# A change to a kernel

A Trainium2 kernel in raw Bass. Each change is traced through the code before it is run; then its result is given, and at the end why.

## The inputs

From the reference program:

~~~python
D_MODEL = 2048
BATCH = 1
SEQ = 512
DEPTH = 1
CHUNK = 64
HEAD_DIM = 64
EPS = 1e-6
MASK_VALUE = -1e30
A_Q_HEADS = 16
A_KV_HEADS = 4
A_GROUP = A_Q_HEADS // A_KV_HEADS
A_WINDOW = 128
A_WINDOW_CHUNKS = A_WINDOW // CHUNK
ROPE_THETA = 500000.0
ROT_DIM = HEAD_DIM // 4
B_HEADS = 16
B_LEFT_CHUNKS = 8
B_BAND = (B_LEFT_CHUNKS + 1) * CHUNK
REL_MIN = -(CHUNK - 1)
REL_MAX = 256
N_REL = REL_MAX - REL_MIN + 1
A_Q_W = A_Q_HEADS * HEAD_DIM
A_KV_W = A_KV_HEADS * HEAD_DIM
B_W = B_HEADS * HEAD_DIM
IN_W = A_Q_W + 2 * A_KV_W + 3 * B_W + 2 * D_MODEL
PEER_HEADS = 8
PEER_KEYS = 128
PEER_EXPERTS = PEER_KEYS * PEER_KEYS
PEER_QDIM = 256
PEER_HALF = PEER_QDIM // 2
PEER_TOPK = 16
TOKEN_BLOCK = 128
kernel_name = "hybrid_swa_sink_chunkrel_peer"
_drawn_inputs = setup_inputs
def setup_inputs(seed: int = 0) -> dict:
    key = jax.random.key(seed)
    ks = jax.random.split(key, 20)
    f32 = jnp.float32
    nrm = lambda k, shape, sc: jax.random.normal(k, shape, f32) * sc
    L = DEPTH
    return {
        'x': nrm(ks[0], (BATCH, SEQ, D_MODEL), 1.0),
        'norm1_gain': 1.0 + nrm(ks[1], (L, D_MODEL), 0.02),
        'w_in': nrm(ks[2], (L, D_MODEL, IN_W), D_MODEL ** -0.5),
        'b_gate': nrm(ks[3], (L, 2 * D_MODEL), 0.02),
        'q_norm_a': 1.0 + nrm(ks[4], (L, HEAD_DIM), 0.02),
        'k_norm_a': 1.0 + nrm(ks[5], (L, HEAD_DIM), 0.02),
        'attn_sinks': nrm(ks[6], (L, A_Q_HEADS), 0.5),
        'q_norm_b': 1.0 + nrm(ks[7], (L, HEAD_DIM), 0.02),
        'k_norm_b': 1.0 + nrm(ks[8], (L, HEAD_DIM), 0.02),
        'rel_bias': nrm(ks[9], (L, B_HEADS, N_REL), 0.1),
        'w_branch_a': nrm(ks[10], (L, A_Q_W, D_MODEL), A_Q_W ** -0.5),
        'w_branch_b': nrm(ks[11], (L, B_W, D_MODEL), B_W ** -0.5),
        'w_out': nrm(ks[12], (L, D_MODEL, D_MODEL), D_MODEL ** -0.5),
        'norm2_gain': 1.0 + nrm(ks[13], (L, D_MODEL), 0.02),
        'peer_w_query': nrm(ks[14], (L, D_MODEL, PEER_HEADS * PEER_QDIM), D_MODEL ** -0.5),
        'peer_sub_keys1': nrm(ks[15], (L, PEER_HEADS, PEER_KEYS, PEER_HALF), PEER_HALF ** -0.5),
        'peer_sub_keys2': nrm(ks[16], (L, PEER_HEADS, PEER_KEYS, PEER_HALF), PEER_HALF ** -0.5),
        'peer_down': nrm(ks[17], (L, PEER_EXPERTS, D_MODEL), D_MODEL ** -0.5),
        'peer_up': nrm(ks[18], (L, PEER_EXPERTS, D_MODEL), PEER_HEADS ** -0.5),
    }
def setup_inputs(seed=0):
    import zlib
    import numpy as np
    out = dict(_drawn_inputs(seed))
    spreads = {}
    factors = {'norm1_gain': 4.901,
     'b_gate': 8.0,
     'q_norm_a': 8.0,
     'k_norm_a': 7.778,
     'attn_sinks': 8.0,
     'q_norm_b': 8.0,
     'k_norm_b': 8.0,
     'rel_bias': 3.658,
     'norm2_gain': 8.0}
    for name, (base, spread) in spreads.items():
        noise = np.random.default_rng([zlib.crc32(name.encode()), seed]).standard_normal(out[name].shape)
        drawn = base * np.exp(spread * noise) if base else spread * noise
        out[name] = __import__('jax').numpy.asarray(drawn.astype(out[name].dtype))
    for name, factor in factors.items():
        out[name] = (out[name] * factor).astype(out[name].dtype)
    return out
~~~

## The kernel

This version passes the check below. Parts that the changes do not touch are left out, as marked.

~~~python
import numpy as np
import concourse.bass as bass
from concourse import mybir
from contextlib import ExitStack
D = 2048
S = 512
P = 128
CT = D // P
TT = S // P
HD = 64
EPS = 1e-6
A_PAIRS = 8
# ... lines 13 to 18 left out
EXPERT_TILES = 128
GROUPS = EXPERT_TILES // 4
# ... lines 21 to 29 left out
N_BLOCKS = B_UP + 4 * GROUPS
XT = 40
TD = S - P - XT
SPARSE = TT - 1
SPT = P + XT
COPIES = P // XT
# ... lines 36 to 47 left out
EARLY_PAIRS = 6 * TOPK
FIRST_ROWS = 24
FIRST_USED = [5, 9, 11, 14, 18, 21]
TURN_X = PAIRS
DOT_X = TURN_X + 1
ADD_X = DOT_X + NX
ADD_3 = ADD_X + NX
N_ITEMS = ADD_3 + PAIRS
T_ROWS, DOT_TILES, ADD_TILES = T_GATES + 2, 101, 125
T_ACT = T_ROWS + DOT_TILES
ITEM_HALF = [2 * T_ROWS + (i - FIRST_ROWS) * 2 * DOT_TILES // (ADD_X - FIRST_ROWS) if i < ADD_X
             else 2 * T_ACT + 2 + (i - ADD_X) * 2 * ADD_TILES // (N_ITEMS - ADD_X)
# ... lines 60 to 67 stand in the diff
CAND_START = [16 * 0] + [16 + 8 * k for k in range(3)] + [40 + 3 * k for k in range(4)] + [52 + k for k in range(8)]
N_CAND = 60
MAIN, AUX, SC, TR, YB = 0, 2, 3, 5, 7
KS, GB, PROD, SCR, SUMS, SPREAD, ROWS = 2, 2, 3, 3, 6, 7, 4
F32, F32R, U32 = mybir.dt.float32, mybir.dt.float32r, mybir.dt.uint32
ACT = mybir.ActivationFunctionType
ALU = mybir.AluOpType
AX = mybir.AxisListType.X
C_G1, C_G2, C_BG, C_QA, C_KA, C_QB, C_KB, C_SINK, C_EPS, N_COLS = 0, 16, 32, 64, 65, 66, 67, 68, 84, 85
def need(eng, sem, value):
    if not (isinstance(value, int) and value <= 0):
        eng.wait_ge(sem, value)
# ... lines 80 to 82 left out
        body(first + 1)
    elif n - first > 2:
        with eng.Fori(first + 1, n) as i:
            body(i)
def build(nc, x_t, w_stream, small, keys_t, rel_ext, consts, down_rows, up_rows, out):
    ctx = ExitStack()
    with ctx:
        sem = lambda name: ctx.enter_context(nc.semaphore(name))
        K = 1024
        BASE = 16512
        def at(name, kb, cols, dt=F32):
            return nc.alloc_sbuf_tensor_at(name, [P, cols], dt, offset=BASE + int(kb * K))
# ... lines 95 to 103 stand in the diff
        xn_hi, xn_lo = at("xn_hi", 53, CT * S, F32R), at("xn_lo", 85, CT * S, F32R)
        y_hi, y_lo = at("y_hi", 53, CT * S, F32R), at("y_lo", 85, CT * S, F32R)
        h = at("h", 53, CT * S)
        s_all = at("s_all", 149, TT * 16 * KEYS)
        gate_buf = at("gate_buf", 149, KEYS * GT)
        e_home = [("w_e0", 0), ("w_e1", 8), ("w_e2", 109), ("w_e3", 40)]
        e_raw = [at(f"{n}_raw", kb, 2048) for n, kb in e_home]
        e_lo = [at(f"{n}_lo", kb, 2048, F32R) for n, kb in e_home]
        e_hi = [at(f"w_e_hi{s}", kb, 2048, F32R) for s, kb in enumerate((16, 32, 24))]
        rows = [at(f"expert_rows{s}", 53 + 8 * s, D) for s in range(SLOTS)]
        sn_hi, sn_lo = at("sn_hi", 85, CT * TD, F32R), at("sn_lo", 117, CT * TD, F32R)
        h_dense = at("h_dense", 149, CT * TD)
        h_sparse = at("h_sparse", 129, CT * SPT)
# ... lines 117 to 121 left out
        act_hi = [[at(f"act_hi{s}_{e}", kb + 1.5 * e, W, F32R) for e in range(4)] for s, kb in enumerate((173, 85))]
        act_lo = [[at(f"act_lo{s}_{e}", kb, W, F32R) for e, kb in enumerate(homes)]
                  for s, homes in enumerate(((179, 187, 188.5, 205), (91, 92.5, 94, 95.5)))]
# ... lines 125 to 127 left out
        hn_hi, hn_lo = at("hn_hi", 85, CT * S, F32R), at("hn_lo", 117, CT * S, F32R)
        q_st, k_st, q_at, k_at = (at(n, 149 + 2 * k, S) for k, n in enumerate(["q_st", "k_st", "q_at", "k_at"]))
        v_raw, v_st, v_at = (at(n, 157 + 2 * k, S) for k, n in enumerate(["v_raw", "v_st", "v_at"]))
        g_raw = [at(f"g_raw{s}", 163 + 2 * s, S) for s in range(3)]
        sq, var, rst, newt = (at(n, 169 + 2 * k, S) for k, n in enumerate(["sq", "var", "rst", "newt"]))
# ... lines 133 to 135 left out
        bias, sc, pt = (at(n, 189 + 4 * k, 2 * S)[:, :].rearrange("p (h c) -> p h c", h=2)
                        for k, n in enumerate(["bias", "scores", "probs_t"]))
# ... lines 138 to 140 left out
        mx, negm, total, rcp = (at(n, 207 + k / 32, 2) for k, n in enumerate(["mx", "negm", "total", "rcp"]))
# ... lines 142 to 146 left out
        ss2, sq2, diag = (at(n, 181 + 2 * k, S) for k, n in enumerate(["ss2", "sq2", "diag"]))
        mean2, root2, newt2 = (at(n, 203 + k / 32, TT) for k, n in enumerate(["mean2", "root2", "newt2"]))
        keys = at("keys", 191, 16 * KEYS)
        q_sb = [at(f"q_sb{s}", 199 + 2 * s, S) for s in range(2)]
        rstd_h = at("rstd_h", 50, S)
        gel_all = [at("gel_all0", 191, 4 * W), at("gel_all1", 141, 4 * W)]
        idx3, idx3_f, acts = at("idx3", 206.75, PAIRS, U32), at("idx3_f", 207.25, PAIRS), at("acts", 198, PAIRS + NX)
        fold = at("fold", 147, XT)
        idx_2, idx_x, gate_x = at("idx_2", 197, PAIRS, U32), at("idx_x", 197.5, NX, U32), at("gate_x", 197.75, NX)
        root_3, root_x = at("root_3", 198.75, 1), at("root_x", 198.8125, 1)
        gate_3 = at("gate_3", 204.5, PAIRS)
        of_extra = slice(P - XT, P)
        i1_all, i2_all, tv_all = (at(n, 181 + 2 * k, S) for k, n in enumerate(["i1_all", "i2_all", "tv_all"]))
# ... lines 160 to 166 stand in the diff
        gel_in = [at("gel_in0", 181, 4 * W), at("gel_in1", 117, 4 * W)]
        g_exp = [at("g_exp0", 199, 4 * W), at("g_exp1", 123, 4 * W)]
        ps = ctx.enter_context(nc.psum_tensor("ps", [P, 8, 512], F32))
        v2_ps, d_ps, tk_f = ps[:, SCR, 0:64], ps[:, SCR, 64:128], ps[:, SCR, 128:256]
        p_f, pk, b_f = (ps[:, SCR, 256 + 64 * k:320 + 64 * k] for k in range(3))
        top_s, top_u, top_1 = pk.bitcast(U32), ps[:, SCR, 448:512].bitcast(U32), pk.bitcast(U32)
        by_row = ps[:, ROWS:ROWS + 4, :].rearrange("p b c -> p (b c)")
        bias_skew = nc.dram_tensor("bias_skew", [16, P * 640], F32).ap()
        gate_dram = nc.dram_tensor("gate_dram", [N_GATE, P, S], F32).ap()
        gel_dram = nc.dram_tensor("gel_dram", [GROUPS, P, 4 * W], F32).ap()
        h_dense_dram = nc.dram_tensor("h_dense_dram", [4, P, 4 * TD], F32).ap()
        h_sparse_dram = nc.dram_tensor("h_sparse_dram", [P, CT * SPT], F32).ap()
        hn_x_dram = nc.dram_tensor("hn_x_dram", [P, D], F32).ap()
        g_dram = nc.dram_tensor("g_dram", [GATE_GROUPS, P, KEYS * GT], F32).ap()
        s_x = [sem(f"x_in{k}") for k in range(4)]
        warm = sem("scratch_cleared")
        s_cols, s_const = sem("columns_in"), sem("consts_in")
        s_ext = sem("rel_ext_spread")
        raw_in = [sem(f"raw_in{s}") for s in range(2)]
        hi_ready, lo_ready = sem("w_hi_ready"), sem("w_lo_ready")
        quarters = sem("mm_quarters")
        sq_acc, xsq, ss_mm = sem("sq_summed"), sem("x_squared"), sem("sum_over_features")
        x_log, x_guess, eps_ready = sem("x_log"), sem("x_rstd_guess"), sem("x_eps_ready")
        xhi_ready, xlo_ready = sem("x_hi_ready"), sem("x_lo_ready")
        mean_ready, v_scaled = sem("mean_square_ready"), sem("values_scaled")
        qs_ready = sem("gains_scaled")
# ... lines 193 to 198 stand in the diff
        s_qk, s_sm, s_exp, s_rcp, s_nrm = sem("scores"), sem("scores_max"), sem("exps"), sem("exps_summed"), sem("probs")
        s_tr, s_pt, s_pv, y_done = sem("probs_transposed"), sem("probs_t_sb"), sem("attended"), sem("y_done")
        bias_in = [sem(f"bias_in{s}") for s in range(2)]
        yhi_ready, ylo_ready = sem("y_hi_ready"), sem("y_lo_ready")
        gin = [sem(f"gate_loaded{s}") for s in range(4)]
        gb_ready, sig_ready, mix_done = sem("gate_biased"), sem("gate_sigmoid"), sem("mix_done")
        xh_in, h_done, ss2_done, ss2_mm, y02 = sem("x_again"), sem("h_done"), sem("h_squares"), sem("h_sum"), sem("h_root")
        diag_ready, rstd2_mm = sem("h_rstd_diagonal"), sem("h_rstd_spread")
        hhi_ready, hlo_ready, rstd_h_ready = sem("h_hi_ready"), sem("h_lo_ready"), sem("h_rstd_ready")
        h_stored, h_scaled = sem("h_stored"), sem("h_times_rstd")
        shi_ready, slo_ready, turned = sem("scaled_hi_ready"), sem("scaled_lo_ready"), sem("sparse_tokens_turned")
        down_out = sem("down_out_of_psum")
# ... lines 211 to 215 left out
        x_ready, acc_x_sb, fold_in, fold_mm = sem("extra_rows_ready"), sem("extra_sum_sb"), sem("fold_in"), sem("extra_sum_folded")
        pre3_ready, gelu3_ready = sem("sparse_pre_ready"), sem("sparse_gelu_ready")
        h_in, h3_in = sem("h_dense_in"), sem("h_sparse_in")
# ... lines 219 to 238 left out
        def keys_of(kind, i):
            return min(i + 1, 2 if kind == "A" else 4)
        def skewed(head):
            return bias_skew[head, 127:127 + P * 639].rearrange("(p c) -> p c", c=639)[:, 0:512]
        @block.sync
        def _(sp):
            def load_x(k):
                sp.dma_start(x_raw[:, 2048 * k:2048 * (k + 1)], x_t[:, 2048 * k:2048 * (k + 1)]).then_inc(s_x[k], 16)
            sp.dma_start(raw[0][:, :], w_stream[0]).then_inc(raw_in[0], 16)
            load_x(0)
            load_x(1)
# ... lines 250 to 256 stand in the diff
            sp.dma_start(sin[:, :], consts[:, 1408:1920]).then_inc(s_const, 16)
            def load(i):
                for s in range(2):
                    need(sp, hi_ready, 2 * i + s - 1)
                    need(sp, lo_ready, 2 * i + s - 1)
                    src = w_stream[2 * i + s] if isinstance(i, int) else w_stream[bass.ds(2 * i + s, 1)].rearrange("a p c -> (a p) c")
                    sp.dma_start(raw[s][:, :], src).then_inc(raw_in[s], 16)
            repeat(sp, B_DOWN // 2, load, 1)
            def load_experts(j):
                b = B_DOWN + j
                if j < 2:
                    sp.wait_ge(hi_ready, b - 1)
                    sp.wait_ge(lo_ready, b - 1)
                else:
                    sp.wait_ge(quarters, 4 * max(B_DOWN, b - 3))
                sp.dma_start(e_raw[j % 4][:, :], w_stream[b]).then_inc(expert_in[j % 4], 16)
            def copy_of_extra(r):
                sp.wait_ge(tk_done, 1)
                sp.wait_ge(idx2_ready, 1)
                first, last = NX * r, min(NX * (r + 1), PAIRS)
                to, part = slice(XT * r, XT * (r + 1)), slice(first, last)
                of_two = slice(P * (SPARSE - 1) + first, P * (SPARSE - 1) + last)
                sp.dma_start(idx_x[to, 0:last - first], idx_2[of_extra, part]).then_inc(idx_x_in, 16)
                sp.dma_start(gate_x[to, 0:last - first], tv_all[of_extra, of_two]).then_inc(gate_x_in, 16)
                sp.dma_start(root_x[to, :], root2[of_extra, SPARSE - 1:SPARSE]).then_inc(root_x_in, 16)
# ... lines 282 to 285 left out
            sp.wait_ge(h3_done, 6)
            by_chunk = lambda t: t.rearrange("p (c t) -> p c t", c=CT)
            sp.dma_start(by_chunk(out)[:, :, TD:S], by_chunk(h_sparse[:, :])).then_inc(s_out, 16)
            for f in range(CT):
                sp.wait_ge(acc_done, CT * (GROUPS - 1) + f + 1)
                sp.dma_start(out[:, S * f:S * f + TD], h_dense[:, TD * f:TD * (f + 1)]).then_inc(s_out, 16)
            sp.wait_ge(s_out, 16 * CT + 16)
        @block.gpsimd
        def _(pool):
            def split(i):
                for s in range(1 if isinstance(i, int) and i == 0 else 0, 2):
# ... lines 297 to 349 left out
        def _(act):
            def hi(base, j, i=0, per=4):
# ... lines 352 to 355 left out
                nc.scalar.activation(whi[s][:, :], raw[s][:, :], ACT.Copy).then_inc(hi_ready, 1)
            def take(b, s, dst):
                act.wait_ge(quarters, 4 * b + 4)
                nc.scalar.activation(dst, ps[:, MAIN + s, :], ACT.Copy).then_inc(tile_out, 1)
# ... lines 360 to 367 left out
            def take_v(t, dst):
                act.wait_ge(vt_ready, t + 1)
                nc.scalar.activation(dst, ps[:, AUX, :], ACT.Copy).then_inc(v_sb, 1)
            def take_gate(b, s, slot, gi, stored):
# ... lines 372 to 374 left out
                dst = gate_dram[gi] if isinstance(gi, int) else gate_dram[bass.ds(gi, 1)].rearrange("a p c -> (a p) c")
                act.dma_start(dst, g_raw[slot][:, :]).then_inc(g_out[slot], 16)
            def probs_out(kind, i, a):
# ... lines 378 to 381 left out
                nc.scalar.activation(pt[:, :, 0:n], ps[:, TR:TR + 2, 0:n], ACT.Copy).then_inc(s_pt, 1)
# ... lines 383 to 393 left out
            def probs(kind, i, a):
                n = keys_of(kind, i) * P
                act.wait_ge(s_rcp, 4 * a + i + 1)
                for hf in range(2):
                    e = nc.scalar.activation(sc[:, hf, 0:n], sc[:, hf, 0:n], ACT.Copy, scale=rcp[:, hf:hf + 1])
# ... lines 399 to 401 left out
            act.dma_start(cols[:, :], small).then_inc(s_cols, 16)
            act.wait_ge(warm, 1)
            nc.scalar.activation(sums[:, 0:1], negm[:, 0:1], ACT.Copy)
            hi(B_PRE, 0)
            act.wait_ge(s_cols, 16)
            for k in range(4):
                if k == 2:
                    hi(B_PRE, 1)
                act.wait_ge(s_x[k], 16)
                for c in range(4 * k, 4 * k + 4):
                    nc.scalar.activation(xn_hi[:, S * c:S * (c + 1)], x_raw[:, S * c:S * (c + 1)], ACT.Identity,
                                         scale=cols[:, C_G1 + c:C_G1 + c + 1]).then_inc(xhi_ready, 1)
# ... lines 414 to 420 stand in the diff
            nc.scalar.activation(rstd_x[:, :], ps[:, AUX, :], ACT.Ln, bias=cols[:, C_EPS:C_EPS + 1],
                                 scale=1.0 / D).then_inc(x_log, 1)
            act.drain()
            nc.scalar.activation(rstd_x[:, :], rstd_x[:, :], ACT.Exp, scale=-0.5).then_inc(x_guess, 1)
            square(0, k_st[:, :])
            take(1, 1, q_at[:, :])
            hi(B_PRE, 3)
            rsqrt_guess(0)
            square(1, q_at[:, :])
            take(2, 0, q_st[:, :])
            hi(B_PRE, 4)
            rsqrt_guess(1)
# ... lines 433 to 438 left out
            def spread_bias(part):
                heads = slice(4 * part, 4 * part + 4)
                act.dma_start(bias_skew[heads].rearrange("h (p c) -> h p c", c=640),
                              rel_ext[heads].rearrange("h (o c) -> h o c", o=1).to_broadcast([4, P, 640])).then_inc(s_ext, 16)
            def pair_a(i, n0):
                n, a = n0 + i, n0 - 1 + i
                b0 = B_ATT_A + 4 * (n0 - 1)
                b = b0 + 4 * i
                if not (isinstance(n, int) and n == 1):
                    take_gate(b - 1, 0, 2, 3 * n - 4, n - 2)
                hi(b0, 1, i)
                if isinstance(n, int) and n == 1:
                    take_v(1, va[1][:, :])
                exps("A", 0, a)
                probs("A", 0, a)
# ... lines 454 to 459 stand in the diff
                probs("A", 1, a)
                if isinstance(n, int):
                    spread_bias(2 * (n - 1))
                probs_out("A", 1, a)
                exps("A", 2, a)
                probs("A", 2, a)
                take_gate(b + 1, 0, 0, 3 * n - 3, n - 1)
                hi(b0, 3, i)
                rsqrt_guess(2 + n)
                probs_out("A", 2, a)
                exps("A", 3, a)
                probs("A", 3, a)
                if isinstance(n, int):
# ... lines 473 to 534 left out
            exps("B", 3, 15)
            probs("B", 3, 15)
            hi(B_EPI, 3)
            probs_out("B", 3, 15)
            for c in range(CT):
                if c == 7:
                    take_gate(B_EPI + 2, 1, 2, 31, 7)
                if c == 8:
                    hi(B_BRANCH, 1)
                act.wait_ge(quarters, 4 * (B_BRANCH - 1) + c // 4 + 1)
                act.wait_ge(y_done, c + 1)
                nc.scalar.activation(y_hi[:, S * c:S * (c + 1)], y_all[:, S * c:S * (c + 1)],
                                     ACT.Copy).then_inc(yhi_ready, 1)
            for slot, count in ((0, 16), (1, 8), (2, 8)):
                act.wait_ge(g_out[slot], 16 * count)
            def branches(i):
                act.wait_ge(ylo_ready, CT)
                need(act, mix_done, 4 * i)
                for f in range(4):
                    act.dma_start(g_in[f][:, :].rearrange("p (g t) -> p g t", g=2),
                                  gate_dram[bass.ds(8 * i + 2 * f, 2)].rearrange("g p t -> p g t")).then_inc(gin[f], 16)
                for f in range(4):
                    hi(B_BRANCH, f + 2, i)
                    act.wait_ge(gb_ready, 4 * i + f + 1)
                    nc.scalar.activation(g_in[f][:, :], g_in[f][:, :], ACT.Sigmoid).then_inc(sig_ready, 1)
            repeat(act, 4, branches)
            act.wait_ge(quarters, 4 * B_OUT)
            act.dma_start(h[:, :], x_t).then_inc(xh_in, 16)
            act.wait_ge(mix_done, 16)
            act.dma_start(keys[:, :], keys_t).then_inc(keys_in, 16)
            act.dma_start(lines, consts[:, 1920 + XT:1952 + XT]).then_inc(lines_in, 16)
            h_by_chunk = h[:, :].rearrange("p (c t) -> p c t", c=CT)
            for t in range(CT):
                hi(B_OUT, t + 2)
                act.wait_ge(h_done, t + 1)
                nc.scalar.activation(hn_hi[:, S * t:S * (t + 1)], h[:, S * t:S * (t + 1)], ACT.Identity,
# ... lines 571 to 574 left out
            act.dma_start(h_sparse_dram.rearrange("p (c t) -> p c t", c=CT), h_by_chunk[:, :, TD:S]).then_inc(h_stored, 16)
            def key_out(t):
                act.wait_ge(ks_mm, t + 1)
                for i in range(TT):
                    e = nc.scalar.activation(s_all[:, bass.ds(16 * KEYS * i + KEYS * t, KEYS)],
                                             ps[:, KS, P * i:P * (i + 1)], ACT.Copy, scale=root2[:, i:i + 1])
                e.then_inc(sall, 1)
            def query_out(t, r):
                act.wait_ge(quarters, 4 * (B_QUERY + t) + 4)
                need(act, ks_mm, t - 1)
                nc.scalar.activation(q_sb[r][:, :], ps[:, MAIN + r, :], ACT.Copy).then_inc(qsb_ready, 1)
            def queries(i):
                for f in range(4):
                    t = 4 * i + f
                    if isinstance(t, int) and t == CT - 1:
                        break
                    if isinstance(t, int) and t == 1:
                        act.wait_ge(root_ready, 1)
                    if not (isinstance(t, int) and t == 0):
                        key_out(t - 1)
                    query_out(t, f % 2)
                    if isinstance(t, int) and t == CT - 2:
# ... lines 597 to 600 left out
                    if isinstance(t, int) and t == 2:
                        act.wait_ge(x_turned, 1)
                        for c in range(4):
                            nc.scalar.activation(hn_x[0:XT, 512 * c:512 * (c + 1)], ps[0:XT, ROWS + c, :],
                                                 ACT.Copy).then_inc(x_sb, 1)
                        act.wait_ge(x_sb, 4)
                        for r in range(COPIES):
                            act.dma_start(hn_x_dram[XT * r:XT * (r + 1), :], hn_x[0:XT, :]).then_inc(x_stored, 16)
                        act.dma_start(hn_x_dram[XT * COPIES:P, :], hn_x[0:P - XT * COPIES, :]).then_inc(x_stored, 16)
                    if isinstance(t, int) and t == 0:
# ... lines 611 to 613 left out
            def peer_hi(j):
# ... lines 615 to 617 left out
                nc.scalar.activation(e_hi[j % 3][:, :], e_raw[j % 4][:, :], ACT.Copy).then_inc(hi_ready, 1)
# ... lines 619 to 638 left out
            def gates_out(n):
                g, q = n // 8, n % 8
                if q == 1:
# ... lines 642 to 644 left out
                    nc.scalar.activation(in_group(0), quad(g_first[:, :]), ACT.Copy)
                act.wait_ge(g_mm, n + 1)
                nc.scalar.activation(quad(g_first[:, :]) if q == 0 else in_group(q), quad(ps[:, GB, :]),
                                     ACT.Copy).then_inc(g_sb, 1)
# ... lines 649 to 657 left out
            def act_high(n, s, e):
                act.wait_ge(a_mul, n + 1)
                nc.scalar.activation(act_hi[s][e][:, :], ps[:, PROD, 0:W], ACT.Copy).then_inc(a_hi, 1)
            def gel_copy(n, e):
# ... lines 662 to 664 left out
                nc.scalar.activation(ps[:, PROD, 0:W], gel_in[s][:, W * e:W * (e + 1)], ACT.Copy).then_inc(gel_ready, 1)
# ... lines 666 to 675 left out
            def extra_rows():
                act.wait_ge(row_used, PAIRS)
                act.wait_ge(row_in[TURN_X % SLOTS], 16 * (TURN_X // SLOTS + 1))
                for c in range(4):
                    nc.scalar.activation(ps[:, ROWS + c, :], rows[TURN_X % SLOTS][:, 512 * c:512 * (c + 1)],
                                         ACT.Copy).then_inc(x_ready, 1)
            for t in range(EXPERT_TILES):
# ... lines 683 to 685 left out
                if t == T_TURN + 1:
                    act.wait_ge(tk_tr, 1)
                    nc.scalar.activation(gt[:, :], ps[:, GB, 0:TD], ACT.Copy).then_inc(gthi_ready, 1)
                if T_FIRST + 3 < t <= T_FIRST + 7:
                    act_high(t - T_FIRST - 4, 0, t - T_FIRST - 4)
                if t == tile_of(TURN_X) + 1:
                    extra_rows()
                if t == T_ACT + 1:
                    act.wait_ge(pre3_ready, 1)
                    nc.scalar.activation(acts[:, :], acts[:, :], ACT.Gelu).then_inc(gelu3_ready, 1)
                peer_hi(t + 2)
                for n in range(N_GATES):
# ... lines 698 to 704 stand in the diff
                    act.wait_ge(root_x_in, 16 * COPIES)
                    load_group(0)
                if t in T_H:
                    c = T_H.index(t)
                    if c == 0:
                        act.wait_ge(g_dma, 16 * GATE_GROUPS)
                        act.wait_ge(idx_ready, 2)
                    act.dma_start(h_dense[:, 4 * TD * c:4 * TD * (c + 1)], h_dense_dram[c]).then_inc(h_in, 16)
                if t == T_FIRST + 8:
                    load_group(1)
                if T_FIRST + 2 < t <= T_FIRST + 6:
                    gel_copy(t - T_FIRST - 3, t - T_FIRST - 3)
# ... lines 717 to 729 stand in the diff
                            act.wait_ge(row_used, used_after(ADD_3 - 1))
                            for c in range(4):
                                nc.scalar.activation(acc_x[:, 512 * c:512 * (c + 1)], ps[:, ROWS + c, :],
                                                     ACT.Copy).then_inc(acc_x_sb, 1)
                        if q == 0 and more:
                            gel_copy(n, 0)
                        if q == 3 and more:
                            act_high(n + 3, 1 - gg, 3)
                        if EXPERT_TILES + 4 * g + q + 2 < 2 * EXPERT_TILES:
                            peer_hi(EXPERT_TILES + 4 * g + q + 2)
                        if q < 3 and more:
                            act_high(n + q, 1 - gg, q)
                            gel_copy(n + q + 1, q + 1)
                        if EXPERT_TILES + 4 * g + q == T_SPARSE_OUT - 2:
                            act.wait_ge(row_used, used_after(N_ITEMS - 1))
                            for c in range(4):
                                nc.scalar.activation(rows[0][:, 512 * c:512 * (c + 1)], ps[:, ROWS + c, :],
                                                     ACT.Copy).then_inc(acc3_sb, 1)
            for i in range(GROUPS // 2):
                up(i)
        @block.vector
        def _(v):
# ... lines 752 to 775 left out
            for k in range(4):
                v.wait_ge(s_x[k], 16)
                for c in range(4 * k, 4 * k + 4):
                    v.wait_ge(xhi_ready, c + 1)
                    vec.scalar_tensor_tensor(out=xn_lo[:, S * c:S * (c + 1)], in0=x_raw[:, S * c:S * (c + 1)],
                                             scalar=cols[:, C_G1 + c:C_G1 + c + 1],
                                             in1=xn_hi[:, S * c:S * (c + 1)].bitcast(F32),
                                             op0=ALU.mult, op1=ALU.subtract).then_inc(xlo_ready, 1)
                for c in {0: range(4), 1: range(4, 8), 2: (), 3: range(8, CT)}[k]:
                    v.wait_ge(xsq, c + 1)
                    if c == 0:
                        vec.tensor_copy(sq[:, :], x_sq[0][:, :]).then_inc(sq_acc, 1)
# ... lines 788 to 794 stand in the diff
            v.wait_ge(x_log, 1)
            vec.tensor_scalar(eps_x[:, :], ps[:, AUX, :], EPS / D, EPS * EPS, ALU.mult, ALU.add).then_inc(eps_ready, 1)
            v.drain()
            def first_rstd():
                v.wait_ge(x_guess, 1)
                vec.tensor_tensor(newt[:, :], eps_x[:, :], rstd_x[:, :], ALU.mult)
                v.drain()
                vec.scalar_tensor_tensor(out=newt[:, :], in0=newt[:, :], scalar=-0.5 / EPS, in1=rstd_x[:, :],
                                         op0=ALU.mult, op1=ALU.mult)
                v.drain()
                vec.scalar_tensor_tensor(out=rstd_x[:, :], in0=newt[:, :], scalar=1.5, in1=rstd_x[:, :],
                                         op0=ALU.add, op1=ALU.mult)
# ... lines 807 to 960 left out
            def low_h(c):
                v.wait_ge(quarters, 4 * (B_QUERY - 1) + c // 4 + 1)
                v.wait_ge(hhi_ready, c + 1)
                vec.scalar_tensor_tensor(out=hn_lo[:, S * c:S * (c + 1)], in0=h[:, S * c:S * (c + 1)],
                                         scalar=cols[:, C_G2 + c:C_G2 + c + 1],
                                         in1=hn_hi[:, S * c:S * (c + 1)].bitcast(F32),
# ... lines 967 to 993 left out
            vec.tensor_tensor(diag[:, :].rearrange("p (i c) -> p i c", i=TT),
                              ident.rearrange("p (o c) -> p o c", o=1).to_broadcast([P, TT, P]),
# ... lines 996 to 1036 left out
            def top_of_heads(lo, hi, pr):
# ... lines 1038 to 1049 left out
                vec.tensor_tensor(w_4, half_of(tk_f, 0),
                                  lines[:, TOPK:2 * TOPK].rearrange("p (u k) -> p u k", u=1).to_broadcast([P, 4, TOPK]), ALU.add)
                v.drain()
            def pick_of_heads(lo, hi, pr):
# ... lines 1054 to 1061 left out
                vec.tensor_tensor(grid, each_row(four(p_f)), line_of(lines[:, 0:TOPK]), ALU.is_ge)
# ... lines 1063 to 1084 left out
            def sparse_indices(first, last):
                part = slice(first, last)
                vec.scalar_tensor_tensor(out=idx3_f[:, part], in0=i1_all[:, P * SPARSE + first:P * SPARSE + last],
# ... lines 1088 to 1090 left out
                vec.tensor_copy(idx3[:, part], idx3_f[:, part]).then_inc(idx3_ready, 1)
# ... lines 1092 to 1119 left out
            sparse = slice(P * SPARSE, P * SPARSE + P)
# ... lines 1121 to 1150 left out
            two = slice(P * (SPARSE - 1), P * SPARSE)
# ... lines 1152 to 1185 left out
            def one_hots(n):
                r = n % 2
                need(v, g_mm, n - 1)
                for t in range(4):
                    tok = slice(4 * n + t, 4 * n + t + 1)
                    vec.tensor_scalar(oh2[r][:, KEYS * t:KEYS * (t + 1)], key_line, i2_t[:, tok], None, ALU.is_equal)
                    e = vec.tensor_scalar(g_oh[r][:, KEYS * t:KEYS * (t + 1)], key_line, i1_t[:, tok], gt[:, tok],
# ... lines 1193 to 1213 left out
            for t in range(T_GATES, EXPERT_TILES):
# ... lines 1215 to 1222 left out
                k = t - T_FIRST - 3
                if 0 < k <= 4:
                    low(k - 1, 0, k - 1)
                if 0 <= k < 4:
                    product(k, k)
                if t == T_ACT:
                    sparse_acts()
                rows_of_half(2 * t + 1)
            def add_dense(g, f):
                if g == 0 and f == 0:
                    v.wait_ge(h_in, 64)
                v.wait_ge(quarters, 4 * B_UP + CT * g + f + 1)
# ... lines 1235 to 1241 stand in the diff
                    part = by_chunk[:, 4 * k:4 * k + 4, XT:SPT]
                    vec.tensor_tensor(part, ps[:, ROWS + k, :].rearrange("p (c t) -> p c t", c=4), part,
                                      ALU.add).then_inc(h3_done, 1)
                v.wait_ge(fold_mm, 1)
                for k in range(2):
                    part = by_chunk[:, 8 * k:8 * k + 8, 0:XT]
                    vec.tensor_tensor(part, ps[:, ROWS + k, 0:8 * XT].rearrange("p (c t) -> p c t", c=8), part,
                                      ALU.add).then_inc(h3_done, 1)
            for g in range(GROUPS):
                s, n, t = 1 - g % 2, 4 * g + 4, EXPERT_TILES + 4 * g
                for q in range(4):
                    add_dense(g, 4 * q)
                    if g + 1 < GROUPS:
                        product(n + q, q)
                    add_dense(g, 4 * q + 1)
                    if g + 1 < GROUPS and q == 3:
# ... lines 1258 to 1260 left out
                    if g + 1 < GROUPS and q < 3:
# ... lines 1262 to 1268 left out
        def _(pe):
            mm = nc.tensor.matmul
            def stream(b, s, tiles, extras=None, before=None, width=S):
                experts = isinstance(b, int) and b >= B_DOWN
# ... lines 1273 to 1277 left out
                for k, (bank, free, rhs) in enumerate(tiles):
                    if free:
                        need(pe, *free)
                    for c in range(per):
                        if before and k == 0:
                            pe.wait_ge(*before(c))
                        w = slice(P * (per * k + c), P * (per * k + c + 1))
                        hi_, lo_ = rhs[c]
                        for lhs, r in ((w_hi, hi_), (w_hi, lo_), (w_lo, hi_)):
                            m = mm(ps[:, bank, 0:width], lhs[:, w], r, start=(n % (3 * per) == 0),
# ... lines 1288 to 1295 left out
            def sum_heads(t, waits=()):
# ... lines 1297 to 1299 left out
                mm(ps[:, AUX, :], head_ones, sq[:, :], start=True, stop=True).then_inc(ss_ready, 1)
            def rotate(t, norm, src):
                pe.wait_ge(nrm_done, norm + 1)
                mm(ps[:, AUX, :], rot_t, src, start=True, stop=True).then_inc(rot_ready, 1)
            def turn_v(t, waits=()):
                for w in waits:
                    need(pe, *w)
                pe.wait_ge(v_scaled, t + 1)
                for i in range(TT):
                    m = nc.tensor.transpose(ps[:, AUX, P * i:P * (i + 1)], v_raw[:, P * i:P * (i + 1)], ident)
                m.then_inc(vt_ready, 1)
            xn = operand(xn_hi, xn_lo)
            def proj(b, s, extras=None, before=None):
                stream(b, s, [(MAIN + s, (tile_out, b - 1), xn)], extras, before)
            def sum_features():
# ... lines 1315 to 1321 stand in the diff
            proj(4, 0, {8: [lambda: sum_heads(2, [(rope_done, 2)])], 42: [lambda: rotate(2, 2, q_st[:, :])],
                        48: [lambda: turn_v(0, [(rope_done, 3)])]})
            def step(kind, G, k, a):
                kk, vv = (ka[G], va[G]) if kind == "A" else (k_at, v_at)
                where = lambda i: range(i + 1 - keys_of(kind, i), i + 1)
                half = lambda hf: slice(HD * hf, HD * hf + HD)
                if k == 0:
                    pe.wait_ge(att_ready, a + 1)
                if k < 4:
                    ts = where(k)
                    if k >= 1:
                        pe.wait_ge(s_sm, 4 * a + k)
                    for hf in range(2):
                        m = mm(ps[:, SC + hf, 0:P * len(ts)], q_at[half(hf), P * k:P * (k + 1)],
                               kk[half(hf), P * ts[0]:P * (k + 1)], start=True, stop=True)
                    m.then_inc(s_qk, 1)
                if 1 <= k <= 4:
# ... lines 1339 to 1342 left out
                    for hf in range(2):
                        for j in range(len(where(i))):
                            m = nc.tensor.transpose(ps[:, TR + hf, P * j:P * (j + 1)], sc[:, hf, P * j:P * (j + 1)], ident)
                    m.then_inc(s_tr, 1)
                if k >= 2:
# ... lines 1348 to 1350 left out
                    for j, t in enumerate(ts):
                        for hf in range(2):
                            m = mm(ps[half(hf), YB, P * i:P * (i + 1)], vv[:, P * t + HD * hf:P * t + HD * hf + HD],
# ... lines 1354 to 1388 left out
            def branches(i):
                for jj in range(2):
                    for side, rhs in enumerate((ya, yb)):
# ... lines 1392 to 1403 left out
            def sum_h():
                pe.wait_ge(ss2_done, CT)
                for i in range(TT):
                    m = mm(ps[:, SUMS, i:i + 1], ss2[:, P * i:P * (i + 1)], ones[:, 0:1], start=True, stop=True)
                m.then_inc(ss2_mm, 1)
            def spread_rstd():
                pe.wait_ge(diag_ready, 1)
                mm(ps[:, SPREAD, :], ones, diag[:, :], start=True, stop=True).then_inc(rstd2_mm, 1)
            hn = operand(hn_hi, hn_lo)
            pe.wait_ge(keys_in, 16)
            def key_scores(t, r):
                pe.wait_ge(qsb_ready, t + 1)
                need(pe, sall, t)
                for i in range(TT):
                    m = mm(ps[:, KS, P * i:P * (i + 1)], q_sb[r][:, P * i:P * (i + 1)],
                           keys[:, bass.ds(KEYS * t, KEYS)], start=True, stop=True)
# ... lines 1420 to 1438 stand in the diff
                    t = 4 * i + f
                    before = (lambda c: (hlo_ready, c + 1)) if isinstance(t, int) and t == 0 else None
                    last = {} if isinstance(t, int) and t == 0 else {24: [lambda t=t, f=f: key_scores(t - 1, (f + 1) % 2)]}
                    if isinstance(t, int) and t == 1:
                        last = {12: [sum_h], 24: last[24], 40: [spread_rstd]}
                    if isinstance(t, int) and t == 2:
                        last = {12: [turn_extra], 24: last[24]}
                    if isinstance(t, int) and t == CT - 1:
                        turn_sparse()
                    stream(B_QUERY + t, f % 2, [(MAIN + f % 2, (qsb_ready, t - 1), hn)], last, before)
            queries(0)
            with pe.Fori(1, 3) as i:
# ... lines 1451 to 1453 left out
            def turn_topk(src, bank):
                for i in range(SPARSE):
                    m = nc.tensor.transpose(ps[:, bank, P * i:P * (i + 1)], src[:, P * i:P * (i + 1)], ident)
# ... lines 1457 to 1464 left out
            def gates(n):
# ... lines 1466 to 1468 left out
                for t in range(4):
                    m = mm(ps[:, GB, KEYS * t:KEYS * (t + 1)], oh2[r][:, KEYS * t:KEYS * (t + 1)],
                           g_oh[r][:, KEYS * t:KEYS * (t + 1)], start=True, stop=True)
                m.then_inc(g_mm, 1)
            for t in range(EXPERT_TILES):
                extras = {12 + 24 * k: [lambda n=n: gates(n)]
                          for k, n in enumerate(n for n in range(N_GATES) if GATE_TILE[n] + 1 == t)}
# ... lines 1476 to 1484 left out
            def turn_sum():
                pe.wait_ge(acc3_sb, 4)
                for c in range(CT):
                    m = nc.tensor.transpose(ps[:, ROWS + c // 4, P * (c % 4):P * (c % 4) + P],
                                            rows[0][:, P * c:P * (c + 1)], ident)
                    if c % 4 == 3:
                        m.then_inc(acc3_tr, 1)
            def fold_extra():
                pe.wait_ge(fold_in, 16)
                pe.wait_ge(h3_done, 2)
                for c in range(CT):
                    m = mm(ps[:, ROWS + c // 8, XT * (c % 8):XT * (c % 8 + 1)], acc_x[:, P * c:P * (c + 1)], fold[:, :], start=True, stop=True)
                m.then_inc(fold_mm, 1)
            for g in range(GROUPS):
# ... lines 1499 to 1508 left out
_INS = ["x_t", "w_stream", "small", "keys_t", "rel_ext", "consts", "down_rows", "up_rows"]
def shape_constants():
    c = np.zeros((P, 1952 + XT), np.float32)
# ... lines 1512 to 1520 left out
    c[:XT * COPIES, 1920:1920 + XT] = (p[:XT * COPIES, None] % XT == np.arange(XT)[None, :])
    c[:, 1920 + XT:1936 + XT] = CAND_START
    c[:, 1936 + XT:] = KEYS * np.diff([0] + CAND_START)
# ... lines 1524 to 1529 left out
    for base in (0, HD):
        for part in (0, rot // 2):
            rows = slice(base + part, base + part + rot // 2)
# ... lines 1533 to 1535 left out
def lay_out(a):
# ... lines 1537 to 1552 left out
    for b, src in enumerate(order):
        w[b] = qa[src[1]] if isinstance(src, tuple) else w_in[src]
    wa = a["w_branch_a"][0].reshape(2, 2, 4, HD, D).transpose(0, 2, 1, 3, 4).reshape(A_QW, D)
    for side, m in enumerate((wa, a["w_branch_b"][0])):
# ... lines 1557 to 1560 left out
    up = a["peer_up"][0].reshape(GROUPS, 4, KEYS, 4, 4, P)
# ... lines 1562 to 1573 left out
    out = dict(x_t=x_t, w_stream=w, small=small, keys_t=keys_t, rel_ext=ext, consts=shape_constants(),
# ... lines 1575 to 1586 left out
~~~

## The check

Each version is built for the chip and then run in the instruction-level simulator with its race detector on. The run must end, and the outputs must be finite and agree with the reference within bounds. A version can fail by a data race, a semaphore race, a deadlock, NaN or inf, wrong values, a read of memory that it has not written, or a refusal by the build. The simulator fills memory that was never written with NaN and refuses most reads of bytes that still belong to an earlier tile.

## Change 1, to the kernel above

~~~diff
--- before.py
+++ after.py
@@ -60,8 +60,8 @@
              for i in range(FIRST_ROWS, N_ITEMS)]
 ITEM_TILE = [k // 2 for k in ITEM_HALF]
 tile_of = lambda i: ITEM_TILE[i - FIRST_ROWS]
-T_FIRST = 104
-T_H = [96, 99, 115, 118]
+T_FIRST, T_LOAD = 109, 104
+T_H = [96, 99, 102, 113]
 T_SUM_X = tile_of(ADD_3 - 1) + 1
 T_SPARSE_OUT = tile_of(N_ITEMS - 1) + 3
 CAND_ROWS = [(0, 1, 16), (1, 3, 8), (4, 4, 3), (8, 8, 1)]
@@ -95,9 +95,10 @@
         raw = [at(f"w_raw{s}", 8 * s, 2048) for s in range(2)]
         whi = [at(f"w_hi{s}", 16 + 8 * s, 2048, F32R) for s in range(2)]
         wlo = [at(f"w_lo{s}", 32 + 8 * s, 2048, F32R) for s in range(2)]
-        cst = at("cst", 48, 4 * 128)
-        ident, head_ones, rot_t, ones = (cst[:, 128 * k:128 * k + 128] for k in range(4))
+        cst = [at(n, 48 + k / 2, 128) for k, n in enumerate(["ident", "head_ones", "rot_t", "ones"])]
+        ident, head_ones, rot_t, ones = (c[:, :] for c in cst)
         mask_a = at("mask_a", 51, 256)
+        head_ones_r, ident_r = at("head_ones_r", 50, 128, F32R), at("ident_r", 48.5, 128, F32R)
         iota = at("iota", 52, 128)
         cols = at("cols", 52.5, N_COLS)
         qscaled = at("qscaled", 52.84375, 2)
@@ -160,7 +161,7 @@
         spent = at("spent", 187, 4 * TOPK * TOPK)
         tk_v, tk_i, cand = at("tk_v", 203.5, 128), at("tk_i", 204, 128, U32), at("cand", 204.5, 4 * N_CAND)
         top_p, st_f, w_sb = at("top_p", 205.5, 64, U32), at("st_f", 205.75, 64), at("w_sb", 206, 64)
-        lines = cst[:, 256:288]
+        lines = rot_t[:, 0:32]
         tv_sum, tv_rec = at("tv_sum", 206.5, 32), at("tv_rec", 206.625, 32)
         gt = at("gt", 187, TD)
         i1_t, i2_t = at("i1_t", 199, TD), at("i2_t", 201, TD)
@@ -193,6 +194,7 @@
         tile_out = sem("tile_out")
         sq_ready, ss_ready, var_ready, nrm_done = sem("sq_ready"), sem("ss_ready"), sem("var_ready"), sem("nrm_done")
         rot_ready, rope_done = sem("rot_ready"), sem("rope_done")
+        rounded, sq_full, sqlo_ready = sem("constants_rounded"), sem("square_in_full"), sem("square_low_ready")
         vt_ready, v_sb = sem("vt_ready"), sem("v_sb")
         g_out = [sem(f"gate_stored{s}") for s in range(3)]
         att_ready = sem("att_operands")
@@ -250,7 +252,8 @@
             load_x(2)
             sp.dma_start(raw[1][:, :], w_stream[1]).then_inc(raw_in[1], 16)
             load_x(3)
-            sp.dma_start(cst[:, 0:512], consts[:, 0:512]).then_inc(s_const, 16)
+            for k in range(4):
+                sp.dma_start(cst[k][:, :], consts[:, 128 * k:128 * k + 128]).then_inc(s_const, 16)
             sp.dma_start(mask_a[:, :], consts[:, 512:768]).then_inc(s_const, 16)
             sp.dma_start(iota[:, :], consts[:, 768:896]).then_inc(s_const, 16)
             sp.dma_start(cos[:, :], consts[:, 896:1408]).then_inc(s_const, 16)
@@ -414,7 +417,7 @@
                 for c in {0: range(4), 1: range(4, 8), 2: (), 3: range(8, CT)}[k]:
                     need(act, sq_acc, c - 3)
                     nc.scalar.activation(x_sq[c % 4][:, :], x_raw[:, S * c:S * (c + 1)], ACT.Square).then_inc(xsq, 1)
-            act.wait_ge(s_const, 80)
+            act.wait_ge(s_const, 128)
             take(0, 0, k_st[:, :])
             hi(B_PRE, 2)
             act.wait_ge(ss_mm, 1)
@@ -454,6 +457,10 @@
                 probs_out("A", 0, a)
                 act.wait_ge(att_ready, a + 1)
                 take(b, 1, q_st[:, :])
+                if isinstance(n, int) and n == 1:
+                    nc.scalar.activation(head_ones_r[:, :], head_ones, ACT.Copy).then_inc(rounded, 1)
+                    act.drain()
+                    nc.scalar.activation(ident_r[:, :], ident, ACT.Copy).then_inc(rounded, 1)
                 square(b, q_st[:, :])
                 hi(b0, 2, i)
                 exps("A", 1, a)
@@ -698,7 +705,7 @@
                     if GATE_TILE[n] + 1 == t:
                         gates_out(n)
                 down(t)
-                if t == T_FIRST:
+                if t == T_LOAD:
                     act.wait_ge(g_dma, 16 * GATE_GROUPS)
                     act.wait_ge(idx_ready, 2)
                     act.wait_ge(gate_x_in, 16 * COPIES)
@@ -717,13 +724,16 @@
             def up(i):
                 for gg in range(2):
                     g = 2 * i + gg
-                    if g == GROUPS // 2:
-                        act.dma_start(h_sparse[:, :], h_sparse_dram).then_inc(h3_in, 16)
-                        act.dma_start(fold[:, :], consts[:, 1920:1920 + XT]).then_inc(fold_in, 16)
                     if g + 2 < GROUPS:
                         if g:
                             act.wait_ge(a_lo, 4 * g + 4)
                         load_group(g + 2)
+                    part = g - GROUPS // 2
+                    if 0 <= part < 4:
+                        c = slice(CT // 4 * SPT * part, CT // 4 * SPT * (part + 1))
+                        act.dma_start(h_sparse[:, c], h_sparse_dram[:, c]).then_inc(h3_in, 16)
+                    if part == 4:
+                        act.dma_start(fold[:, :], consts[:, 1920:1920 + XT]).then_inc(fold_in, 16)
                     more, n = g + 1 < GROUPS, 4 * g + 4
                     for q in range(4):
                         if EXPERT_TILES + 4 * g + q == T_SUM_X:
@@ -788,7 +798,7 @@
                     else:
                         vec.tensor_tensor(sq[:, :], sq[:, :], x_sq[c % 4][:, :], ALU.add).then_inc(sq_acc, 1)
                     v.drain()
-            v.wait_ge(s_const, 80)
+            v.wait_ge(s_const, 128)
             for k, c in enumerate((C_QA, C_QB)):
                 vec.tensor_scalar(qscaled[:, k:k + 1], cols[:, c:c + 1], HD ** -0.5, None, ALU.mult).then_inc(qs_ready, 1)
             vec.tensor_scalar(neg_sink[:, :], cols[:, C_SINK:C_SINK + 16], -1.0, None, ALU.mult)
@@ -1235,7 +1245,7 @@
                 hf = h_dense[:, TD * f:TD * (f + 1)]
                 vec.tensor_tensor(hf, ps[:, (CT * g + f + 2) % 3, 0:TD], hf, ALU.add).then_inc(acc_done, 1)
             def add_sparse():
-                v.wait_ge(h3_in, 16)
+                v.wait_ge(h3_in, 64)
                 by_chunk = h_sparse[:, :].rearrange("p (c t) -> p c t", c=CT)
                 for k in range(4):
                     v.wait_ge(acc3_tr, k + 1)
@@ -1315,7 +1325,7 @@
                 pe.wait_ge(sq_acc, CT)
                 mm(ps[:, AUX, :], ones, sq[:, :], start=True, stop=True).then_inc(ss_mm, 1)
             proj(0, 0, before=lambda c: (xlo_ready, c + 1))
-            pe.wait_ge(s_const, 80)
+            pe.wait_ge(s_const, 128)
             proj(1, 1, {30: [sum_features]})
             proj(2, 0, {8: [lambda: sum_heads(0, [(eps_ready, 1)])], 42: [lambda: rotate(0, 0, k_st[:, :])]})
             proj(3, 1, {8: [lambda: sum_heads(1, [(rope_done, 1)])], 42: [lambda: rotate(1, 1, q_at[:, :])]})
@@ -1420,19 +1430,20 @@
                 m.then_inc(ks_mm, 1)
             def turn_extra():
                 pe.wait_ge(rstd_h_ready, 1)
+                pe.wait_ge(rounded, 2)
                 for c in range(CT):
                     tok = slice(S * c + TD, S * c + TD + XT)
                     to = ps[0:XT, ROWS + c // 4, P * (c % 4):P * (c % 4) + P]
-                    mm(to, hn_hi[:, tok].bitcast(F32), ident, start=True, stop=False)
-                    m = mm(to, hn_lo[:, tok].bitcast(F32), ident, start=False, stop=True)
+                    mm(to, hn_hi[:, tok], ident_r[:, :], start=True, stop=False)
+                    m = mm(to, hn_lo[:, tok], ident_r[:, :], start=False, stop=True)
                 m.then_inc(x_turned, 1)
             def turn_sparse():
                 pe.wait_ge(x_sb, 4)
                 for c in range(CT):
                     tok = slice(S * c + P * SPARSE, S * c + S)
                     to = ps[:, ROWS + c // 4, P * (c % 4):P * (c % 4) + P]
-                    mm(to, hn_hi[:, tok].bitcast(F32), ident, start=True, stop=False)
-                    m = mm(to, hn_lo[:, tok].bitcast(F32), ident, start=False, stop=True)
+                    mm(to, hn_hi[:, tok], ident_r[:, :], start=True, stop=False)
+                    m = mm(to, hn_lo[:, tok], ident_r[:, :], start=False, stop=True)
                 m.then_inc(turned, 1)
             def queries(i):
                 for f in range(4):
~~~

### Trace

1. The hunks, in order.
 - `T_FIRST` goes from 104 to 109, a new `T_LOAD` is 104, and `T_H` becomes 96, 99, 102, 113.
 - `cst` becomes four 128-column tensors from 48 KiB. New F32R tensors are `head_ones_r` at 50 and `ident_r` at 48.5.
 - `lines` is now `rot_t[:, 0:32]`.
 - Semaphores `rounded`, `sq_full` and `sqlo_ready` are added.
 - The constants arrive in four DMAs on `s_const`, and three waits become 128.
 - ACT writes `head_ones_r` and `ident_r` in `pair_a` at n == 1.
 - The first group load moves to `T_LOAD`.
 - In `up`, `h_sparse` is loaded in four parts on `h3_in`, and `fold` at part 4. `add_sparse` waits for 64.
 - `turn_extra` (which waits for `rounded`) and `turn_sparse` use `ident_r` with F32R operands.

2. Does `s_const` reach 128? Four DMAs, then `mask_a`, `iota`, `cos` and `sin`, make eight, so 8 * 16 = 128. All eight must land before any of the three waits passes. This holds.

3. Where do the constants lie? Each has 128 * 4 = 512 bytes, half a KiB. `ident` is 48 to 48.5, `head_ones` 48.5 to 49, `rot_t` 49 to 49.5, `ones` 49.5 to 50. These are the old places. `lines` was `cst[:, 256:288]`, whose start is 49, so `rot_t[:, 0:32]` names the same bytes.
 `head_ones_r` takes 50 to 50.5. Of the printed tensors only `rstd_h` (50 to 52) covers it, and no printed line reads `head_ones_r` afterwards. Tensors in the omitted allocation lines cannot be judged.
 `ident_r` takes 48.5 to 49, which is exactly `head_ones`.

4. Who still reads `head_ones` after that write? The printed `sum_heads` has `mm(ps[:, AUX, :], head_ones, sq[:, :], start=True, stop=True).then_inc(ss_ready, 1)`. No hunk alters it, and `head_ones` is bound to `cst[1]`. No printed line redirects it to `head_ones_r`; an omitted line that the diff leaves alone cannot hold that new name.
 ACT at n = 1 executes, in order:
 `take(b, 1, q_st[:, :])`; the copy of `head_ones` to `head_ones_r`; a drain; the copy of `ident` to `ident_r`; `square(b, q_st[:, :])`.
 After the second copy the bytes at 48.5 are the 128 x 128 identity.

5. Is there an access that the write races with? `sum_heads(0)` and `(1)` are extras of `proj(2)` and `proj(3)`, and `sum_heads(2)` of `proj(4)`. The ACT write stands behind `take(b, 1)`, which waits for `quarters` 4 * b + 4, the end of block b = `B_ATT_A`. The Trainium skill's page "TensorE: Matmul & The Clock Gate" says matmuls start and complete in program order, so the earlier sums have finished if their blocks are no later than b. `B_ATT_A` is in an omitted line, but the pair's attention uses operands already normed from blocks 0 and 2.
 The next head sum needs the square of block b, which ACT issues after both copies on a FIFO queue. The body of `square` and the wait of `sum_heads` are omitted; the names `sq_ready` and `ss_ready` indicate that order. The read then meets the identity in an ordered manner, not as a printed race. Between the two copies, the drain separates the read of `head_ones` from its overwrite.

6. What does that sum give? `head_ones` sums the squares over each 64-row head. With the identity, `ps[:, AUX, :]` at a row holds only that row's own square. The norm is then taken per element: a value q is divided by a root built from q squared rather than from the mean of 64 squares. The result is nearly a constant times the sign of q, times the gain.
 The sums before the write (0, 1 and 2) are right, so the first pair keeps its operands. From the square of block b at n = 1 onward, the query tile is wrong, and so is every later head sum for A's remaining pairs and for B.
 Are these values finite? The sum is a nonnegative square with an epsilon term prepared for this norm, and the scores pass through a max subtraction. Nothing printed creates an infinity. With the gains near 8, probabilities change grossly, so `y_all`, `h` and the output differ far beyond rounding.

7. Is `ident_r` itself sound for its new uses? ACT writes it as F32R; 0 and 1 survive rounding. PE waits for `rounded` 2 before `turn_extra`; `turn_sparse` follows on the same queue. Both increments come from ACT in order. `hn_hi` and `hn_lo` are F32R tensors, as `operand(hn_hi, hn_lo)` already uses. The output of `turn_extra` is `ps[0:XT]`, 40 partitions by 128 columns in one bank, started by hi and added by lo. This closes.
 `ident` at 48 is not overwritten, so the transposes keep their operand.

8. Does the new schedule break the gate or gelu buffers? At t = 104 `load_group(0)` runs behind the same `g_dma` and `idx_ready` waits as before. `T_H` starts at 96 with those waits too. `h_dense` is 16 * 344 * 4 = 22016 bytes, 149 to 170.5 KiB, below `act_hi0` at 173. `act_high` for group 0 now runs at t = 113 to 116, `gel_copy` at 112 to 115, `load_group(1)` at 117. `product` runs at k = 0 to 3, t = 112 to 115, and `low` to t = 116. All are below 128. V and ACT both use `T_FIRST`, so their order shifts together.

9. Do the `h_sparse` parts cover the tensor? Each is 4 * 168 = 672 columns; parts 0 to 3 load at g = 16 to 19, reaching 2688 = 16 * 168. They post 64 on `h3_in`, matching `v.wait_ge(h3_in, 64)`, the full total, so partial completions cannot satisfy it. `fold` loads at g = 20 and posts 16, which `fold_extra` awaits. ACT does not need the sparse result before g = 20 by any printed wait. The range 129 to 139.5 misses `gel_all1` at 141 and `fold` at 147.
 The unused `sq_full` and `sqlo_ready` have no waits and hang nothing.

10. Weighing. The certain fault on every schedule is the overwrite of `head_ones` by `ident_r` while `sum_heads` still reads it. It is expected to build and run to the end with finite but wrong outputs. A race against a head sum in an omitted line, or a complaint about bytes named by another tensor, is a smaller possibility. The forecast is wrong values.

Verdict before the run: it gives wrong values (chance of passing: 4 in 100).

### Result

The version read memory that it had not written, or went out of bounds.

~~~text
RuntimeError: Attempt to read data for sbuf tensor head_ones_56 (id: 13) accessed memory that's potentially conflicting with
  - ident_r_61 (line 94, 
~~~

## Trying a fix

Step 4 found this fault. The message's read of `head_ones_56` (id 13) is most likely `sum_heads`; `ident_r_61` owns the shared bytes at 48.5 KiB. Line 94 belongs to `ident_r`'s allocation through `at`; the text is cut there. The `ident_r` write has to follow the last head sum.

~~~diff
--- before.py
+++ after.py
@@ -460,6 +460,4 @@
                 if isinstance(n, int) and n == 1:
                     nc.scalar.activation(head_ones_r[:, :], head_ones, ACT.Copy).then_inc(rounded, 1)
-                    act.drain()
-                    nc.scalar.activation(ident_r[:, :], ident, ACT.Copy).then_inc(rounded, 1)
                 square(b, q_st[:, :])
                 hi(b0, 2, i)
@@ -567,4 +565,5 @@
             repeat(act, 4, branches)
             act.wait_ge(quarters, 4 * B_OUT)
+            nc.scalar.activation(ident_r[:, :], ident, ACT.Copy).then_inc(rounded, 1)
             act.dma_start(h[:, :], x_t).then_inc(xh_in, 16)
             act.wait_ge(mix_done, 16)
~~~

At `quarters` 4 * `B_OUT` the attention and branch matmuls are complete, so no head sum should still need 48.5 to 49 KiB. `turn_extra` comes in the query blocks and still waits for `rounded` 2, one increment from each copy, so nothing hangs. No space is added. The remaining risks are a left-out owner of 50 to 50.5 KiB under `head_ones_r`, and the moved `h_dense` loads, which the first fault could have hidden. Chance of passing: 77 in 100.

The patched version passed the check.

The run bears out that moving the `ident_r` copy past the head sums cures the fault; the patched version was not run on a chip. It shows no fault from `head_ones_r` or the moved `h_dense` loads in this check. That F32R constant is still written with no printed reader, so its half of the change stays unused. The `ident_r` copy now waits for `quarters`; a place right after the `y_done` loop should serve too, since that loop ends by waiting for `quarters` 4 * `B_BRANCH`, but the bodies of the attention steps are partly left out.

## Why change 1 failed

The rule comes from the message and from the check's text: the simulator refuses most reads through one tensor of bytes since written through another, even when those bytes hold finite data. Before the change no F32R constant was written over `cst`, and `turn_extra` and `turn_sparse` read `ident` itself.

A chip would be harmed too. By the code, PE would multiply by the identity, so each later norm would use a single square instead of a head's sum (not run on a chip).

The trace in hindsight. Steps 3 to 5 found the overlap, the write and the later reader. Step 6, "The result is nearly a constant times the sign of q", describes what the identity would compute, and as arithmetic it stands; but in the simulator no such value reaches the output. The false step is 10, which expected the version to "run to the end". It mentioned "a complaint about bytes named by another tensor", yet ranked it as a smaller possibility without testing it. The check's text says that the simulator refuses most reads of bytes that still belong to an earlier tile, which shows that it tracks which tensor owns the bytes. With no printed rewrite of `head_ones` before the next head sum, a refusal was the outcome to expect, before any output is compared. The counts in steps 2 and 9 and the size of `h_dense` in step 8 hold, and the patched version passed with them unchanged.

To carry over. When a new tensor is placed by hand over an existing constant, list every later read under the old name. If one follows the write, and the bytes are not first written again under the old name, expect the simulator, which refuses most such reads, to refuse that read before any wrong value reaches the comparison.
